# A change to a kernel

A Trainium2 kernel in Tile. Each change is traced through the code before it is run; then its result is given, and at the end why.

## The inputs

From the reference program:

~~~python
D_MODEL = 1024
BATCH = 1
SEQ = 512
DEPTH = 1
ML_HEADS = 4
ML_WIDTH = D_MODEL
ML_HEAD_DIM = ML_WIDTH // ML_HEADS
ML_CHUNK = 64
CONV_WIDTH = 4
FOX_HEADS = 8
FOX_WIDTH = D_MODEL
FOX_HEAD_DIM = FOX_WIDTH // FOX_HEADS
Q_BLOCK = 128
POOL_GROUPS = 4
POOL_WIDTH = D_MODEL
POOL_GROUP_DIM = POOL_WIDTH // POOL_GROUPS
POOL_WINDOWS = (2, 4, 8, 16)
N_BRANCH = 3
EPS = 1e-6
SPLIT_SIZES = ((ML_WIDTH,) * 5 + (ML_HEADS,) * 2 + (FOX_WIDTH,) * 4 + (FOX_HEADS,)
               + (POOL_WIDTH,) * 2 + (N_BRANCH * D_MODEL,))
N_IN = sum(SPLIT_SIZES)
SPLIT_POINTS = tuple(np.cumsum(SPLIT_SIZES)[:-1].tolist())
kernel_name = "hybrid_mlstm_fox_pool_gated"
_first_inputs = setup_inputs
_narrow_inputs = setup_inputs
~~~

The reference program's inputs, by name, type and shape:

~~~text
x: float32 [1, 512, 1024]
norm_g: float32 [1, 1024]
w_in: float32 [1, 1024, 14352]
conv_w: float32 [1, 4, 2048]
ml_bi: float32 [1, 4]
ml_bf: float32 [1, 4]
ml_norm_g: float32 [1, 1024]
fox_bf: float32 [1, 8]
pool_w: float32 [1, 4, 256, 256]
pool_scale: float32 [1, 1024]
w_branch: float32 [1, 3, 1024, 1024]
w_out: float32 [1, 1024, 1024]
final_g: float32 [1024]
~~~

## The kernel

This version passes the check below. Parts that the changes do not touch are left out, as marked.

~~~python
import contextlib
import concourse.bass as bass
import concourse.tile as tile
from concourse import mybir
from concourse.masks import make_identity
F32 = mybir.dt.float32
F32R = mybir.dt.float32r
AF = mybir.ActivationFunctionType
ALU = mybir.AluOpType
AX = mybir.AxisListType
P = 128
S = 512
D = 1024
KT = D // P
NT = S // P
AH = 4
BH = 8
WINDOWS = (2, 4, 8, 16)
# ... lines 19 to 37 stand in the diff
        if g % 2 == 0:
            u += [("pw", g // 2)]
        if g == 0:
            for d in range(KT):
                u += [("g", 0, d), ("wb", 0, d)]
    for hp in range(BH // 2):
        for h in (2 * hp, 2 * hp + 1):
            if h % 2:
                u += [("bv", hp, 0), ("bv", hp, 1)]
            u += [("bq", h), ("bk", h), ("bz", h)]
        if hp == 0:
            for d in range(KT):
                u += [("g", 2, d), ("wb", 2, d)]
    u += [("g", 1, d) for d in range(KT)] + [("wb", 1, d) for d in range(KT)]
    for e in range(2):
        for kp in range(4):
            u += [("wo", e, kp)]
    return u
VG = 2 * P + 16
K0 = (0, 3, 6, 8)
def width(u):
    return (K0[u[1] + 1] - K0[u[1]]) * VG if u[0] == "av0" else D
class Units:
    def __init__(self, nc, pool, w, order):
        self.nc, self.pool, self.w, self.order = nc, pool, w, order
# ... lines 63 to 76 stand in the diff
        self.load(i + 1)
        raw = self.loaded[i]
# ... lines 79 to 88 stand in the diff
        assert i < len(self.ready), what
        self.taken += 1
        return self.ready[i]
    def done(self, n):
# ... lines 93 to 99 stand in the diff
        wp = ctx.enter_context(tc.tile_pool(name="wp", bufs=4))
        wk = ctx.enter_context(tc.tile_pool(name="wk", bufs=11))
        st = ctx.enter_context(tc.tile_pool(name="st", bufs=1))
        sm = ctx.enter_context(tc.tile_pool(name="sm", bufs=4))
        ps = ctx.enter_context(tc.tile_pool(name="ps", bufs=5, space=bass.MemoryType.PSUM))
        dr = ctx.enter_context(tc.tile_pool(name="dr", bufs=1, space=bass.MemoryType.DRAM))
        ctx.enter_context(tc.manual_schedule())
        units = Units(nc, wp, w, plan())
        def work(name, shape=(P, S), dt=F32):
            return wk.tile(list(shape), dt, tag="work", name=name)
        def big(name, shape=(P, D), dt=F32):
            return st.tile(list(shape), dt, tag="big", name=name, bufs=10)
        def mx(name):
            return ps.tile([P, S], F32, tag="mx", name=name, bufs=5)
        def pj(name):
            return ps.tile([P, S], F32, tag="pj", name=name, bufs=3)
        def split(hi, lo, full):
            nc.scalar.copy(out=hi, in_=full)
            nc.vector.tensor_tensor(out=lo, in0=full, in1=hi.bitcast(F32), op=ALU.subtract)
        def mm3(out_, a, b, start, stop):
            ah, al = a
            bh, bl = b
            nc.tensor.matmul(out_, lhsT=ah, rhs=bh, start=start, stop=False)
            nc.tensor.matmul(out_, lhsT=ah, rhs=bl, start=False, stop=False)
# ... lines 124 to 138 stand in the diff
        def rows_rstd(ss, n, name):
            r = sm.tile([P, 1], F32, tag="rstd", name=f"r_{name}")
            nc.scalar.activation(out=r, in_=ss, func=AF.Sqrt, bias=epsc, scale=1.0 / n)
# ... lines 142 to 247 stand in the diff
            vf = st.tile([P, 2 * P], F32, tag="vf", name=f"{what}f{i}", bufs=1)
            uv = []
            def mm(pr):
                if pr == 0:
                    for half in range(2):
                        uv.append([t_.rearrange("p (k c) -> p k c", c=2 * P)
                                   for t_ in units.take(what, i, half)])
                o = pj(f"{what}{i}_{pr}")
                for j in range(2):
                    sl = slice((2 * pr + j) * P, (2 * pr + j + 1) * P)
                    for k in range(KT):
                        wh, wl = uv[k // 4]
                        mm3(o[:, j * 256:(j + 1) * 256], (hT[0][:, k, sl], hT[1][:, k, sl]),
                            (wh[:, k % 4], wl[:, k % 4]), k == 0, k == KT - 1)
                return o
            def evac(pr, o):
                o2 = o.rearrange("p (t c) -> p t c", c=2 * P)
                split(vhi[:, 2 * pr:2 * pr + 2], vlo[:, 2 * pr:2 * pr + 2], o2)
                if pr:
                    nc.scalar.copy(out=vf, in_=o2[:, 1])
# ... lines 268 to 273 stand in the diff
        def gates1():
# ... lines 275 to 283 stand in the diff
            nc.scalar.activation(out=u_, in_=z, func=AF.Abs)
            nc.scalar.activation(out=u_, in_=u_, func=AF.Exp, scale=-1.0)
        def gates2():
            z, lp, u_, w_, r_ = [gr[k] for k in ("z", "lp", "u", "w", "r")]
            nc.vector.tensor_scalar(out=w_, in0=u_, scalar1=1.0, scalar2=None, op0=ALU.add)
            nc.scalar.activation(out=lp, in_=w_, func=AF.Ln)
            nc.vector.scalar_tensor_tensor(out=r_, in0=w_, scalar=-1.0, in1=u_, op0=ALU.add,
                                           op1=ALU.subtract)
            nc.scalar.activation(out=u_, in_=lp, func=AF.Exp, scale=-1.0)
        def gates3():
            n = 72
            z, lp, u_, w_, r_ = [gr[k] for k in ("z", "lp", "u", "w", "r")]
            nc.vector.tensor_tensor(out=r_, in0=r_, in1=u_, op=ALU.mult)
            nc.vector.tensor_tensor(out=r_, in0=lp, in1=r_, op=ALU.subtract)
            lf = w_
# ... lines 299 to 320 stand in the diff
            gr["a4"] = a4
        def gates4():
            tp = mx("tp_a")
            for t in range(NT):
                nc.tensor.transpose(tp[:, t * AH:(t + 1) * AH], gr["a4"][:, t * P:(t + 1) * P],
                                    ident[:AH, :AH])
            nc.vector.tensor_copy(out=aT, in_=tp[:, :NT * AH])
        def ys_tile(name):
            y = big(name, (P, 2, S), F32R)
            return y[:, 0], y[:, 1]
        PM = (slice(0, 512), slice(512, 896), slice(896, 1152))
        def pm_tiles(name):
            hi = st.tile([P, 1152], F32R, tag="pmh", name=f"{name}h", bufs=1)
            lo = st.tile([P, 1152], F32R, tag="pml", name=f"{name}l", bufs=1)
            return ([hi[:, s_] for s_ in PM], [lo[:, s_] for s_ in PM],
                    st.tile([P, P], F32, tag="pmf", name=f"{name}f", bufs=1))
        ysA, ysB, ysC = [], [], []
        def mlstm_head(h):
# ... lines 339 to 341 left out
            def bcast():
                env["nmb"] = nmb = work(f"nmb{h}")
                env["exb"] = exb = sm.tile([P, S], F32, tag="exb", name=f"exb{h}", bufs=1)
                nc.gpsimd.dma_start(out=nmb, in_=rows[h:h + 1, :].partition_broadcast(P))
                nc.gpsimd.dma_start(out=exb, in_=rows[4 + h:5 + h, :].partition_broadcast(P))
            def emat():
                nmb = env["nmb"]
                nmm = work(f"nmm{h}")
                nc.gpsimd.affine_select(out=nmm, in_=nmb, pattern=[[0, NT], [1, P]],
                                        compare_op=ALU.is_ge, fill=NEG, base=0, channel_multiplier=-1)
                e = st.tile([P, 1280], F32, tag="emat", name=f"e{h}", bufs=1)
                env["e"] = [e[:, s_] for s_ in PM] + [e[:, 1152:]]
                for sb in range(NT):
                    s0 = sb * P
                    ac = aT[:, sb * AH + h:sb * AH + h + 1]
                    es = env["e"][sb]
                    if sb < NT - 1:
                        nc.scalar.activation(out=es[:, P:], in_=nmb[:, s0 + P:], func=AF.Exp, bias=ac)
                    nc.scalar.activation(out=es[:, :P], in_=nmm[:, s0:s0 + P], func=AF.Exp, bias=ac)
# ... lines 361 to 367 stand in the diff
                                            scalar2=None, op0=ALU.mult)
                    for j in range(1, 4):
                        nc.vector.scalar_tensor_tensor(
                            out=acc[:, j:], in0=u_[:, :S - j], scalar=col(C_CONV, ci * 4 + 3 - j),
                            in1=acc[:, j:], op0=ALU.mult, op1=ALU.add)
                    accs[nm, c] = acc
                at(0, rest)
                if nm == "ak" and c == 1:
                    at(0, silus)
            def silus():
                for nm in ("aq", "ak"):
                    hi = st.tile([P, 2, S], F32R, tag=f"{nm}h", name=f"{nm}h{h}", bufs=1)
                    lo = st.tile([P, 2, S], F32R, tag=f"{nm}l", name=f"{nm}l{h}", bufs=1)
                    fl = st.tile([P, 2, P], F32, tag=f"{nm}f", name=f"{nm}f{h}", bufs=1)
                    qk[nm] = (hi, lo, fl)
                    for c in range(2):
                        acc = accs[nm, c]
                        nc.scalar.activation(out=acc, in_=acc, func=AF.Silu)
                        split(hi[:, c], lo[:, c], acc)
                        nc.gpsimd.tensor_copy(out=fl[:, c], in_=acc[:, S - P:])
            def scores():
                (qh, ql, qf), (kh, kl, kf) = qk["aq"], qk["ak"]
                os_ = []
                for sb in range(NT):
                    s0 = sb * P
                    o = mx(f"sA{h}_{sb}")
                    if sb < NT - 1:
                        for c in range(2):
                            mm3(o[:, s0:], (kh[:, c, s0:s0 + P], kl[:, c, s0:s0 + P]),
# ... lines 397 to 401 left out
                    os_.append(o)
                env["pm"] = ph, pl, pf = pm_tiles(f"pA{h}")
                for sb in range(NT):
                    e = env["e"][sb]
                    nc.vector.scalar_tensor_tensor(out=pf if sb == NT - 1 else e, in0=os_[sb][:, sb * P:],
                                                   scalar=1.0 / 16.0, in1=e, op0=ALU.mult, op1=ALU.mult)
                for sb in range(NT - 1):
                    split(ph[sb], pl[sb], env["e"][sb])
            def values():
                vhi, vlo, vf = env["v"]
                ph, pl, pf = env["pm"]
                den = mx(f"den{h}")
                for sb in range(NT):
# ... lines 415 to 418 left out
                    else:
                        nc.tensor.matmul(den[:, s0:], lhsT=ones, rhs=pf, start=False, stop=True)
                nums = []
                for c in range(2):
                    num = mx(f"num{h}{c}")
                    cl = slice(c * P, (c + 1) * P)
                    for sb in range(NT):
                        s0 = sb * P
                        if sb < NT - 1:
                            mm3(num[:, s0:], (vhi[:, sb, cl], vlo[:, sb, cl]), (ph[sb], pl[sb]),
                                sb == 0, False)
                        else:
                            nc.tensor.matmul(num[:, s0:], lhsT=vf[:, cl], rhs=pf, start=False, stop=True)
                    nums.append(num)
                dn = work(f"dn{h}")
                nc.scalar.activation(out=dn, in_=den, func=AF.Abs)
                nc.vector.tensor_tensor(out=dn, in0=dn, in1=env["exb"], op=ALU.max)
                nc.vector.reciprocal(out=dn, in_=dn)
                env["hs"] = hs = [work(f"h{h}{c}") for c in range(2)]
                for c in range(2):
                    nc.vector.tensor_tensor(out=hs[c], in0=nums[c], in1=dn, op=ALU.mult)
            def squares():
                hs = env["hs"]
                sq = [work(f"sq{h}{c}") for c in range(2)]
                for c in range(2):
                    nc.scalar.activation(out=sq[c], in_=hs[c], func=AF.Square)
                nc.gpsimd.tensor_tensor(out=sq[0], in0=sq[0], in1=sq[1], op=ALU.add)
                s2 = [work(f"s2{h}{i}", dt=F32R) for i in range(2)]
                split(s2[0], s2[1], sq[0])
                env["s2"] = s2
            def norms():
                sso = mx(f"ss{h}")
                nc.tensor.matmul(sso, lhsT=onesr, rhs=env["s2"][0], start=True, stop=False)
                nc.tensor.matmul(sso, lhsT=onesr, rhs=env["s2"][1], start=False, stop=True)
                rr = work(f"rr{h}")
                nc.scalar.activation(out=rr, in_=sso, func=AF.Sqrt, bias=epsc, scale=1.0 / 256.0)
                nc.vector.reciprocal(out=rr, in_=rr)
                env["rr"] = rr
            def outs():
                for c in range(2):
                    hh = env["hs"][c]
                    nc.vector.tensor_tensor(out=hh, in0=hh, in1=env["rr"], op=ALU.mult)
                    nc.vector.tensor_tensor(out=hh, in0=hh, in1=env["g"][:, c], op=ALU.mult)
# ... lines 462 to 496 stand in the diff
                at(2, squares)
# ... lines 498 to 506 stand in the diff
            wdw = WINDOWS[g]
            tg = "aq" if g % 2 == 0 else "ak"
            env = {}
            def cu(c, o):
                if c == 0:
                    env["dh"] = st.tile([P, 2, S], F32R, tag=f"{tg}h", name=f"dh{g}", bufs=1)
                    env["dl"] = st.tile([P, 2, S], F32R, tag=f"{tg}l", name=f"dl{g}", bufs=1)
                u_, a, b = [work(f"pb{g}{c}{i}", (P, S + PAD)) for i in range(3)]
                nc.gpsimd.memset(u_[:, :PAD], 0.0)
                nc.scalar.copy(out=u_[:, PAD:], in_=o)
                def rest():
                    cur, first, k = u_, 0, 1
                    while k < wdw:
                        nxt = a if cur is not a else b
                        first += k
                        nc.vector.tensor_tensor(out=nxt[:, first:], in0=cur[:, first:],
                                                in1=cur[:, first - k:S + PAD - k], op=ALU.add)
                        cur = nxt
                        k *= 2
                    pre = C_PRE + 15 * g
                    nc.vector.tensor_tensor(out=cur[:, PAD:PAD + wdw - 1], in0=cur[:, PAD:PAD + wdw - 1],
                                            in1=cs[:, pre:pre + wdw - 1], op=ALU.mult)
                    nc.vector.scalar_tensor_tensor(out=cur[:, PAD:], in0=cur[:, PAD:], scalar=1.0 / wdw,
                                                   in1=u_[:, PAD:], op0=ALU.mult, op1=ALU.subtract)
                    split(env["dh"][:, c], env["dl"][:, c], cur[:, PAD:])
                at(0, rest)
            def cz(c, o):
                env["z", c] = z = work(f"cz{g}{c}")
                nc.scalar.activation(out=z, in_=o, func=AF.Silu)
            for c in range(2):
                unit(("cu", 2 * g + c), lambda o, c=c: cu(c, o))
            unit(("cz", 2 * g), lambda o: cz(0, o))
            def mm():
                o = proj("cz", 2 * g + 1)
                if g % 2 == 0:
                    pw[:] = [t_.rearrange("p (g k c) -> p g k c", g=2, k=2)
                             for t_ in units.take("pw", g // 2)]
                env["py"] = []
                for c in range(2):
                    p_ = mx(f"py{g}{c}")
                    cl = slice(c * P, (c + 1) * P)
                    for k in range(2):
                        mm3(p_, (pw[0][:, g % 2, k, cl], pw[1][:, g % 2, k, cl]),
                            (env["dh"][:, k], env["dl"][:, k]), k == 0, k == 1)
                    env["py"].append(p_)
                return o
            def evac(o):
                cz(1, o)
                def rest():
                    for c in range(2):
                        z = env["z", c]
                        nc.vector.scalar_tensor_tensor(out=z, in0=env["py"][c],
                                                       scalar=col(C_PS, 2 * g + c), in1=z,
                                                       op0=ALU.mult, op1=ALU.mult)
                        yh, yl = ys_tile(f"yC{g}{c}")
                        split(yh, yl, z)
                        ysC.append((yh, yl))
                at(0, rest)
            step(mm, evac, 1 if g % 2 == 0 else 2)
        vB = [None]
        def fox_head(h):
            cl = slice((h % 2) * P, (h % 2 + 1) * P)
            tg = "aq" if h % 2 == 0 else "ak"
            env = {}
            def qk_out(c, o):
                if c == 0:
                    env["h"] = st.tile([P, 2, S], F32R, tag=f"{tg}h", name=f"qkh{h}", bufs=1)
                    env["l"] = st.tile([P, 2, S], F32R, tag=f"{tg}l", name=f"qkl{h}", bufs=1)
                    env["f"] = st.tile([P, 2, P], F32, tag=f"{tg}f", name=f"qkf{h}", bufs=1)
                    env["nf"] = sm.tile([P, S], F32, tag="exb", name=f"nfb{h}", bufs=1)
                    nc.gpsimd.dma_start(out=env["nf"], in_=rows[8 + h:9 + h, :].partition_broadcast(P))
                split(env["h"][:, c], env["l"][:, c], o)
                nc.scalar.copy(out=env["f"][:, c], in_=o[:, :P])
            def scores():
                qh, kh = env["h"][:, 0], env["h"][:, 1]
                ql, kl = env["l"][:, 0], env["l"][:, 1]
                os_ = []
                for i in range(NT):
                    n, q0 = (i + 1) * P, i * P
# ... lines 586 to 594 left out
                for i in range(NT):
                    n, q0 = (i + 1) * P, i * P
# ... lines 597 to 614 left out
            def turn():
                env["pm"] = ph, pl, pf = pm_tiles(f"pB{h}")
                for kb in range(NT):
                    q0 = kb * P
                    tp = mx(f"tpB{h}{kb}")
# ... lines 620 to 625 left out
            def values():
                vhi, vlo, vf = vB[0]
                ph, pl, pf = env["pm"]
                o = mx(f"oB{h}")
                for kb in range(NT):
                    q0 = kb * P
# ... lines 632 to 652 left out
        def g_step(n, d):
            def evac(o):
# ... lines 655 to 657 left out
        def wb_step(n, d, ys, first, last):
            def mm():
                hi, lo = [t_.rearrange("p (k c) -> p k c", c=P) for t_ in units.take("wb", n, d)]
                o = pj(f"yb{n}{d}")
                for k in range(KT):
                    mm3(o, (hi[:, k], lo[:, k]), ys[k], k == 0, k == KT - 1)
                return o
            def evac(o):
                g_ = gate[n, d]
                if first:
                    merged[d] = st.tile([P, S], F32, tag="mg", name=f"mg{d}", bufs=8)
# ... lines 669 to 702 left out
        def out_mm(o, t, k, u):
            wh, wl = [u_[:, (k % 2) * S:(k % 2 + 1) * S] for u_ in u]
            tl = slice(t * P, (t + 1) * P)
            mm3(o, (mh[:, k, tl], ml[:, k, tl]), (wh, wl), k == 0, k == KT - 1)
        def half(e, t, o):
            rt = res[t][:, e * S:(e + 1) * S]
            nc.vector.tensor_tensor(out=rt, in0=o, in1=rt, op=ALU.add)
            ss = sm.tile([P, 1], F32, tag="fss", name=f"fss{e}{t}", bufs=8)
            junk = work(f"fsq{e}{t}")
            nc.scalar.activation(out=junk, in_=rt, func=AF.Square, accum_out=ss)
            return rt, ss
        os_ = [mx(f"out0{t}") for t in range(NT)]
        for kp in range(4):
            def mm(kp=kp):
                u = units.take("wo", 0, kp)
                for t in range(NT):
                    for k in (2 * kp, 2 * kp + 1):
                        out_mm(os_[t], t, k, u)
            step(mm)
        for t in range(NT):
            rt, ss = half(0, t, os_[t])
            ss0.append(ss)
            nc.gpsimd.tensor_tensor(out=rt, in0=rt, in1=fgb[:, :S], op=ALU.mult)
        us = [units.take("wo", 1, kp) for kp in range(4)]
        for t in range(NT):
            o = mx(f"out1{t}")
            for k in range(KT):
                out_mm(o, t, k, us[k // 2])
            rt, ss = half(1, t, o)
            sst = sm.tile([P, 1], F32, tag="ss", name=f"fst{t}")
            nc.vector.tensor_tensor(out=sst, in0=ss0[t], in1=ss, op=ALU.add)
            r = rows_rstd(sst, D, f"f{t}")
            nc.vector.scalar_tensor_tensor(out=rt, in0=rt, scalar=r, in1=fgb[:, S:], op0=ALU.mult,
                                           op1=ALU.mult)
            nc.scalar.activation(out=res[t][:, :S], in_=res[t][:, :S], func=AF.Copy, scale=r)
            nc.sync.dma_start(out=out[t * P:(t + 1) * P, S:], in_=rt)
            nc.sync.dma_start(out=out[t * P:(t + 1) * P, :S], in_=res[t][:, :S])
SPLIT = (D,) * 5 + (AH,) * 2 + (D,) * 4 + (BH,) + (D,) * 2 + (3 * D,)
NAMES = ("aq", "ak", "av", "ao", "az", "ai", "af", "bq", "bk", "bv", "bz", "bf", "cu", "cz", "g")
def pack(np, w_in, pool_w, w_branch, w_out):
# ... lines 743 to 746 left out
    units = []
    for u in plan():
        kind = u[0]
        if kind in ("av", "bv"):
            c0 = off[kind] + u[1] * 256
            b = w_in[u[2] * 512:(u[2] + 1) * 512, c0:c0 + 256].reshape(4, P, 256)
        elif kind == "av0":
            k0, k1 = K0[u[1]], K0[u[1] + 1]
            r = slice(k0 * P, k1 * P)
            parts = [w_in[r, off["av"]:off["av"] + 2 * P], w_in[r, off["ai"]:off["ai"] + 2 * AH],
                     w_in[r, off["bf"]:off["bf"] + BH]]
            b = np.concatenate(parts, axis=1).reshape(k1 - k0, P, VG)
        elif kind == "pw":
            b = pool_w[2 * u[1]:2 * u[1] + 2].reshape(4, P, 256)
        elif kind == "wb":
            b = w_branch[u[1]][:, u[2] * P:(u[2] + 1) * P].reshape(KT, P, P)
        elif kind == "wo":
            b = w_out[u[2] * 256:(u[2] + 1) * 256, u[1] * S:(u[1] + 1) * S].reshape(2, P, S)
        else:
            c0 = off[kind] + (u[1] * D + u[2] * P if kind == "g" else u[1] * P)
            b = w_in[:, c0:c0 + P].reshape(KT, P, P)
        units.append(b.transpose(1, 0, 2).reshape(P, -1))
    w = np.zeros((len(units), P, D), np.float32)
    for i, b in enumerate(units):
        w[i, :, :b.shape[1]] = b
    return w
def kernel(x, norm_g, w_in, conv_w, ml_bi, ml_bf, ml_norm_g, fox_bf, pool_w, pool_scale,
           w_branch, w_out, final_g):
    import numpy as np
# ... lines 776 to 781 stand in the diff
    for g, wdw in enumerate(WINDOWS):
        for t in range(wdw - 1):
            cols[:, C_PRE + 15 * g + t] = wdw / (t + 1.0)
    cols[0:AH, C_GB] = ml_bi[0]
    cols[32:32 + AH, C_GB] = ml_bf[0]
# ... lines 787 to 795 stand in the diff
    args = [nc.dram_tensor(n, a.shape, F32, kind="ExternalInput").ap() for n, a in arrays.items()]
    o = nc.dram_tensor("out_y", (S, D), F32, kind="ExternalOutput").ap()
    with tile.TileContext(nc) as tc:
        trunk(tc, *args, o)
    r = run_bass_kernel_spmd(nc, [arrays], core_ids=[0])
    return r.results[0]["out_y"].reshape(1, S, D)
~~~

## The check

Each version is built for the chip and then run in the instruction-level simulator with its race detector on. The run must end, and the outputs must be finite and agree with the reference within bounds. A version can fail by a data race, a semaphore race, a deadlock, NaN or inf, wrong values, a read of memory that it has not written, or a refusal by the build. The simulator fills memory that was never written with NaN and refuses most reads of bytes that still belong to an earlier tile. Tile gives a tile its slot at its first write; tiles of one tag take their slots in the order in which the code first writes them, while other ready work may be reordered; a deadlock over slots is found when the kernel is built.

## Change 1, to the kernel above

~~~diff
--- before.py
+++ after.py
@@ -19,19 +19,19 @@
 EPS = 1e-6
 NEG = -3.0e38
 SLOTS = 4
-WARM = 9
-C_MNG = 0
-C_PS = 8
-C_CONV = 16
-C_PRE = 80
-C_GB = 140
-C_W = 141
+WARM = 13
+C_NG = 0
+C_MNG = 8
+C_PS = 16
+C_CONV = 24
+C_PRE = 88
+C_GB = 148
+C_W = 149
 def plan():
-    u = [("av0", 0), ("av0", 1), ("av0", 2)]
+    u = []
     for h in range(AH):
         u += [("aq", 2 * h), ("aq", 2 * h + 1), ("ak", 2 * h), ("ak", 2 * h + 1)]
-        if h:
-            u += [("av", h, 0), ("av", h, 1)]
+        u += [("av", h, 0), ("av", h, 1)] if h else [("av0", 0), ("av0", 1), ("av0", 2)]
         u += [("az", 2 * h), ("az", 2 * h + 1), ("ao", 2 * h), ("ao", 2 * h + 1)]
     for g in range(4):
         u += [("cu", 2 * g), ("cu", 2 * g + 1), ("cz", 2 * g), ("cz", 2 * g + 1)]
@@ -63,14 +63,19 @@
         self.loaded, self.ready = [], []
         self.taken = 0
         self.free = 0
-    def load(self, n):
+    def load(self, n, parts=1):
         while len(self.loaded) < min(n, len(self.order)):
             i = len(self.loaded)
             raw = self.pool.tile([P, D], F32, tag="wraw", name=f"wraw{i}", bufs=3)
             raw = raw[:, :width(self.order[i])]
-            self.nc.sync.dma_start(out=raw, in_=self.w[i][:, :width(self.order[i])])
             self.loaded.append(raw)
-    def split(self, eng=None):
+            if parts == 1:
+                self.fill(i, 0, 1)
+    def fill(self, i, part, parts):
+        n = width(self.order[i]) // parts
+        sl = slice(part * n, (part + 1) * n)
+        self.nc.sync.dma_start(out=self.loaded[i][:, sl], in_=self.w[i][:, sl])
+    def split(self, parts=1):
         nc, i = self.nc, len(self.ready)
         if i >= len(self.order):
             return
@@ -79,10 +84,17 @@
         n = width(self.order[i])
         hi = self.pool.tile([P, D], F32R, tag="whi", name=f"whi{i}", bufs=SLOTS)[:, :n]
         lo = self.pool.tile([P, D], F32R, tag="wlo", name=f"wlo{i}", bufs=SLOTS)[:, :n]
-        nc.scalar.copy(out=hi, in_=raw)
-        (eng or nc.vector).tensor_tensor(out=lo, in0=raw, in1=hi.bitcast(F32), op=ALU.subtract)
         self.ready.append((hi, lo))
-        self.load(i + 3)
+        def part(j):
+            sl = slice(j * n // parts, (j + 1) * n // parts)
+            nc.scalar.copy(out=hi[:, sl], in_=raw[:, sl])
+            nc.vector.tensor_tensor(out=lo[:, sl], in0=raw[:, sl], in1=hi[:, sl].bitcast(F32),
+                                    op=ALU.subtract)
+        if parts > 1:
+            return part
+        part(0)
+        if i >= SLOTS:
+            self.load(i + 3)
     def take(self, *what):
         i = self.taken
         assert self.order[i] == what, (i, self.order[i], what)
@@ -93,7 +105,7 @@
         self.free += n
         while len(self.ready) < min(self.free + SLOTS, len(self.order)):
             self.split()
-def trunk(tc, x, w, cols, ng, fg, out):
+def trunk(tc, x, xt_in, w, cols, fg, out):
     nc = tc.nc
     with contextlib.ExitStack() as ctx:
         const = ctx.enter_context(tc.tile_pool(name="const", bufs=1))
@@ -124,15 +136,16 @@
             nc.tensor.matmul(out_, lhsT=al, rhs=bh, start=False, stop=stop)
         todo = {}
         now = [0]
-        def at(delay, fn):
-            todo.setdefault(now[0] + delay, []).append(fn)
+        def at(delay, fn, late=False):
+            todo.setdefault(now[0] + delay, ([], []))[late].append(fn)
         def step(mm, evac=None, used=1):
             o = mm()
             if evac:
                 evac(o)
             units.done(used)
-            for fn in todo.pop(now[0], []):
-                fn()
+            while any(todo.get(now[0], ())):
+                here = todo[now[0]]
+                (here[0] or here[1]).pop(0)()
             now[0] += 1
         def col(base, i, n=P):
             return cs[:n, base + i:base + i + 1]
@@ -142,106 +155,110 @@
             r2 = sm.tile([P, 1], F32, tag="rstd", name=f"r2_{name}")
             nc.vector.reciprocal(out=r2, in_=r)
             return r2
+        cs = const.tile([P, C_W], F32, tag="cs", name="cs")
+        nc.scalar.dma_start(out=cs, in_=cols)
+        xT = [st.tile([P, S], F32, tag="mg", name=f"xT{k}", bufs=8) for k in range(KT)]
         xs = []
-        for t in range(NT):
+        def x_load(t):
             xt = big(f"x{t}")
             nc.sync.dma_start(out=xt, in_=x[t * P:(t + 1) * P, :])
             xs.append(xt)
-            units.load(min(t + 1, 3))
+        units.load(1, 2)
+        for k in range(KT):
+            if k in (0, 2):
+                units.fill(0, k // 2, 2)
+            if k == 4:
+                units.load(2)
+            nc.sync.dma_start(out=xT[k], in_=xt_in[k])
         epsc = const.tile([P, 1], F32, tag="eps", name="epsc")
         nc.gpsimd.memset(epsc, EPS)
         ones = const.tile([P, P], F32, tag="ones", name="ones")
         nc.gpsimd.memset(ones, 1.0)
-        grow = big("grow", (1, D))
-        nc.gpsimd.dma_start(out=grow, in_=ng)
-        cs = const.tile([P, C_W], F32, tag="cs", name="cs")
-        nc.gpsimd.dma_start(out=cs, in_=cols)
         warm = sm.tile([P, 1], F32, tag="warm", name="warm", bufs=1)
         nc.scalar.activation(out=warm, in_=epsc, func=AF.Sqrt)
         ident = const.tile([P, P], F32, tag="ident", name="ident")
         make_identity(nc, ident)
         onesr = const.tile([P, P], F32R, tag="onesr", name="onesr")
         nc.gpsimd.memset(onesr.bitcast(F32), 1.0)
-        gt = big("gt", (P, NT, 72))
-        nc.gpsimd.memset(gt, 0.0)
-        gon = big("gr_ones", (72, S))
-        nc.gpsimd.memset(gon, 1.0)
-        wps = pj("warm_ps")
-        for i in range(WARM):
+        wps = mx("warm_ps")
+        for _ in range(WARM):
             nc.tensor.matmul(wps[:, :P], lhsT=ones, rhs=ones, start=True, stop=True)
-        gb = [mx(f"gb{e}") for e in range(2)]
-        for e in range(2):
-            nc.tensor.matmul(gb[e], lhsT=ones[:1, :], rhs=grow[:, e * S:(e + 1) * S], start=True,
-                             stop=True)
         hT = [st.tile([P, KT, S], F32R, tag=f"hT{i}", name=f"hT{i}", bufs=1) for i in range(2)]
-        hn = [big(f"hn{t % 2}_{t}") if t < 2 else None for t in range(NT)]
-        v0 = (st.tile([P, NT, 2 * P], F32R, tag="vhi", name="av0hi", bufs=1),
-              st.tile([P, NT, 2 * P], F32R, tag="vlo", name="av0lo", bufs=1),
-              st.tile([P, 2 * P], F32, tag="vf", name="av0f", bufs=1))
-        rst = {}
+        hg = [big(f"hg{k}", (P, 2, S), F32R) for k in range(KT)]
+        hG = [[hg[k][:, i] for k in range(KT)] for i in range(2)]
+        def g_split(k):
+            hi, lo = hg[k][:, 0], hg[k][:, 1]
+            nc.scalar.activation(out=hi, in_=xT[k], func=AF.Copy, scale=col(C_NG, k))
+            nc.vector.scalar_tensor_tensor(out=lo, in0=xT[k], scalar=col(C_NG, k), in1=hi.bitcast(F32),
+                                           op0=ALU.mult, op1=ALU.subtract)
+        rcol = const.tile([P, NT], F32, tag="rcol", name="rcol")
+        rB = const.tile([P, S], F32, tag="rB", name="rB")
         def x_square(t):
-            if hn[t] is None:
-                hn[t] = big(f"hn{t}")
             ss = sm.tile([P, 1], F32, tag="ss", name=f"ss{t}")
-            nc.scalar.activation(out=hn[t], in_=xs[t], func=AF.Square, accum_out=ss)
-            rst[t] = rows_rstd(ss, D, f"x{t}")
-        def x_norm(t, e):
-            el = slice(e * S, (e + 1) * S)
-            nc.vector.scalar_tensor_tensor(out=hn[t][:, el], in0=xs[t][:, el], scalar=rst[t],
-                                           in1=gb[e], op0=ALU.mult, op1=ALU.mult)
-            tp = pj(f"tp{t}_{e}")
-            for j in range(4):
-                k = e * 4 + j
-                nc.tensor.transpose(tp[:, j * P:(j + 1) * P], hn[t][:, k * P:(k + 1) * P], ident)
-            return tp
-        def x_split(t, e, tp):
-            tp4 = tp.rearrange("p (k c) -> p k c", c=P)
-            hi, lo = [h_[:, e * 4:e * 4 + 4, t * P:(t + 1) * P] for h_ in hT]
-            split(hi, lo, tp4)
-        def v0_mm(t, us):
-            o = mx(f"av0_{t}")[:, :VG]
-            sl = slice(t * P, (t + 1) * P)
-            for k in range(KT):
-                j = k // 3
-                mm3(o, (hT[0][:, k, sl], hT[1][:, k, sl]),
-                    (us[j][0][:, k - K0[j]], us[j][1][:, k - K0[j]]), k == 0, k == KT - 1)
-            return o
-        def v0_out(t, o):
-            vhi, vlo, vf = v0
-            split(vhi[:, t], vlo[:, t], o[:, :2 * P])
-            for c, k, w_ in ((0, 0, AH), (AH, 32, AH), (2 * AH, 64, BH)):
-                nc.vector.tensor_copy(out=gt[:, t, k:k + w_], in_=o[:, 2 * P + c:2 * P + c + w_])
-            if t == NT - 1:
-                nc.scalar.copy(out=vf, in_=o[:, :2 * P])
-        us = []
+            nc.scalar.activation(out=xs[t], in_=xs[t], func=AF.Square, accum_out=ss)
+            r = sm.tile([P, 1], F32, tag="rstd", name=f"r_x{t}")
+            nc.scalar.activation(out=r, in_=ss, func=AF.Sqrt, bias=epsc, scale=1.0 / D)
+            nc.vector.reciprocal(out=rcol[:, t:t + 1], in_=r)
+        def r_rows():
+            dg = work("rdiag")[:, :S]
+            for t in range(NT):
+                nc.vector.tensor_scalar(out=dg[:, t * P:(t + 1) * P], in0=ident, scalar1=rcol[:, t:t + 1],
+                                        scalar2=None, op0=ALU.mult)
+            o = mx("rB_ps")
+            for t in range(NT):
+                sl = slice(t * P, (t + 1) * P)
+                nc.tensor.matmul(o[:, sl], lhsT=ones, rhs=dg[:, sl], start=True, stop=True)
+            nc.scalar.copy(out=rB, in_=o)
+        def h_norm(k):
+            f = work(f"hn{k}")
+            nc.vector.scalar_tensor_tensor(out=f, in0=xT[k], scalar=col(C_NG, k), in1=rB, op0=ALU.mult,
+                                           op1=ALU.mult)
+            split(hT[0][:, k], hT[1][:, k], f)
+        first = [units.split(2)]
+        first[0](0)
+        g_split(0)
+        g_split(1)
+        first[0](1)
+        units.load(2)
+        g_split(2)
+        g_split(3)
+        first.append(units.split(2))
+        first[1](0)
+        first[1](1)
+        for k in range(4, KT):
+            g_split(k)
+        x_load(0)
+        units.load(3)
+        x_load(1)
         x_square(0)
-        for t in range(NT):
-            if t < 3:
-                units.split(nc.gpsimd)
-                us.append([t_.rearrange("p (k c) -> p k c", c=VG) for t_ in units.take("av0", t)])
-            tps = [x_norm(t, e) for e in range(2)]
-            if t + 1 < NT:
-                x_square(t + 1)
-            for e in range(2):
-                x_split(t, e, tps[e])
-            if t >= 2:
-                o = v0_mm(t - 2, us)
-                v0_out(t - 2, o)
-        for t in (2, 3):
-            if t == 2:
-                units.split()
-            o = v0_mm(t, us)
-            if t == 3:
-                units.done(3)
-            v0_out(t, o)
-        def proj(*what):
+        x_load(2)
+        units.split()
+        x_square(1)
+        x_load(3)
+        units.load(4)
+        x_square(2)
+        x_square(3)
+        units.split()
+        def proj(*what, raw=False):
             hi, lo = [t_.rearrange("p (k c) -> p k c", c=P) for t_ in units.take(*what)]
             o = pj("_".join(str(s) for s in what))
+            h = hG if raw else [[h_[:, k] for k in range(KT)] for h_ in hT]
             for k in range(KT):
-                mm3(o, (hi[:, k], lo[:, k]), (hT[0][:, k, :], hT[1][:, k, :]), k == 0, k == KT - 1)
+                mm3(o, (hi[:, k], lo[:, k]), (h[0][k], h[1][k]), k == 0, k == KT - 1)
             return o
-        def unit(what, evac):
-            step(lambda: proj(*what), evac)
+        def unit(what, evac, raw=False):
+            step(lambda: proj(*what, raw=raw), evac)
+        def pair0():
+            ws = []
+            for c in range(2):
+                ws.append([t_.rearrange("p (k c) -> p k c", c=P) for t_ in units.take("aq", c)])
+            os_ = [mx(f"aq_{c}") for c in range(2)]
+            for kh in range(2):
+                for c in range(2):
+                    for k in range(4 * kh, 4 * kh + 4):
+                        mm3(os_[c], (ws[c][0][:, k], ws[c][1][:, k]), (hG[0][k], hG[1][k]), k == 0,
+                            k == KT - 1)
+            return os_
         def v_steps(what, i):
             vhi = st.tile([P, NT, 2 * P], F32R, tag="vhi", name=f"{what}hi{i}", bufs=1)
             vlo = st.tile([P, NT, 2 * P], F32R, tag="vlo", name=f"{what}lo{i}", bufs=1)
@@ -268,6 +285,36 @@
             step(lambda: mm(0), lambda o: evac(0, o), 0)
             step(lambda: mm(1), lambda o: evac(1, o), 2)
             return vhi, vlo, vf
+        def v0_steps():
+            vhi = st.tile([P, NT, 2 * P], F32R, tag="vhi", name="av0hi", bufs=1)
+            vlo = st.tile([P, NT, 2 * P], F32R, tag="vlo", name="av0lo", bufs=1)
+            vf = st.tile([P, 2 * P], F32, tag="vf", name="av0f", bufs=1)
+            gt = work("gt", (P, NT, 72))
+            gr["gt"] = gt
+            def mm():
+                nc.gpsimd.memset(gt, 0.0)
+                us = [[t_.rearrange("p (k c) -> p k c", c=VG) for t_ in units.take("av0", j)]
+                      for j in range(3)]
+                for t in range(NT):
+                    o = mx(f"av0_{t}")
+                    sl = slice(t * P, (t + 1) * P)
+                    for k in range(KT):
+                        j = k // 3
+                        mm3(o[:, :VG], (hG[0][k][:, sl], hG[1][k][:, sl]),
+                            (us[j][0][:, k - K0[j]], us[j][1][:, k - K0[j]]), k == 0, k == KT - 1)
+                    r = rcol[:, t:t + 1]
+                    nc.scalar.activation(out=vhi[:, t], in_=o[:, :2 * P], func=AF.Copy, scale=r)
+                    nc.vector.scalar_tensor_tensor(out=vlo[:, t], in0=o[:, :2 * P], scalar=r,
+                                                   in1=vhi[:, t].bitcast(F32), op0=ALU.mult,
+                                                   op1=ALU.subtract)
+                    for c, k, w_ in ((0, 0, AH), (AH, 32, AH), (2 * AH, 64, BH)):
+                        nc.vector.tensor_scalar(out=gt[:, t, k:k + w_],
+                                                in0=o[:, 2 * P + c:2 * P + c + w_], scalar1=r,
+                                                scalar2=None, op0=ALU.mult)
+                    if t == NT - 1:
+                        nc.scalar.activation(out=vf, in_=o[:, :2 * P], func=AF.Copy, scale=r)
+            step(mm, None, 3)
+            return vhi, vlo, vf
         rows = dr.tile([16, S], F32, tag="rows", name="rows")
         aT = const.tile([P, NT * AH], F32, tag="aT", name="aT")
         gr = {}
@@ -275,9 +322,12 @@
             n = 72
             o = mx("gates")[:n]
             for t in range(NT):
-                nc.tensor.transpose(o[:, t * P:(t + 1) * P], gt[:, t], ident)
-            for k in ("z", "lp", "u", "w", "r"):
-                gr[k] = big(f"gr_{k}", (n, S))
+                nc.tensor.transpose(o[:, t * P:(t + 1) * P], gr["gt"][:, t], ident)
+            for tag, n0, n1, sz in (("pmh", "z", "lp", 1152), ("pml", "u", "w", 1152),
+                                    ("emat", "r", "gon", 1280)):
+                t_ = st.tile([P, sz], F32, tag=tag, name=f"gr_{n0}", bufs=1)
+                gr[n0], gr[n1] = t_[:n, :S], t_[:n, S:2 * S]
+            nc.gpsimd.memset(gr["gon"], 1.0)
             z, lp, u_, w_, r_ = [gr[k] for k in ("z", "lp", "u", "w", "r")]
             nc.vector.tensor_scalar(out=z, in0=o, scalar1=cs[:n, C_GB:C_GB + 1], scalar2=None,
                                     op0=ALU.add)
@@ -299,22 +349,22 @@
             nc.vector.scalar_tensor_tensor(out=lf, in0=z, scalar=0.0, in1=r_, op0=ALU.min,
                                            op1=ALU.subtract)
             csum = lp
-            nc.vector.tensor_tensor_scan(out=csum, data0=gon[:n], data1=lf, initial=0.0, op0=ALU.mult,
+            nc.vector.tensor_tensor_scan(out=csum, data0=gr["gon"], data1=lf, initial=0.0, op0=ALU.mult,
                                          op1=ALU.add)
             nc.vector.tensor_scalar(out=w_[64:72], in0=csum[64:72], scalar1=-1.0, scalar2=None,
                                     op0=ALU.mult)
             nc.gpsimd.dma_start(out=rows[8:16], in_=w_[64:72])
-            b4 = big("gr_b4", (AH, S))
+            b4 = u_[:AH]
             nc.vector.tensor_copy(out=b4, in_=csum[32:36])
-            a4 = big("gr_a4", (AH, S))
+            a4 = z[:AH]
             nc.vector.tensor_tensor(out=a4, in0=z[:AH], in1=b4, op=ALU.subtract)
             m4 = r_[:AH]
             nc.vector.tensor_tensor_scan(out=m4, data0=a4, data1=a4, initial=0.0, op0=ALU.max,
                                          op1=ALU.max)
-            nm = u_[:AH]
+            nm = csum[:AH]
             nc.vector.tensor_scalar(out=nm, in0=m4, scalar1=-1.0, scalar2=None, op0=ALU.mult)
             nc.gpsimd.dma_start(out=rows[0:4], in_=nm)
-            mt = z[:AH]
+            mt = b4
             nc.vector.tensor_tensor(out=mt, in0=b4, in1=m4, op=ALU.add)
             nc.scalar.activation(out=mt, in_=mt, func=AF.Exp, scale=-1.0)
             nc.gpsimd.dma_start(out=rows[4:8], in_=mt)
@@ -361,7 +411,10 @@
             def conv(nm, c, o):
                 ci = (0 if nm == "aq" else 8) + 2 * h + c
                 u_ = work(f"cu{nm}{h}{c}")
-                nc.scalar.copy(out=u_, in_=o)
+                if h:
+                    nc.scalar.copy(out=u_, in_=o)
+                else:
+                    nc.vector.tensor_tensor(out=u_, in0=o, in1=rB, op=ALU.mult)
                 def rest():
                     acc = work(f"cv{nm}{h}{c}")
                     nc.vector.tensor_scalar(out=acc, in0=u_, scalar1=col(C_CONV, ci * 4 + 3),
@@ -462,35 +515,52 @@
                     yh, yl = ys_tile(f"yA{h}{c}")
                     split(yh, yl, hh)
                     ysA.append((yh, yl))
+            def scaled(o, name):
+                if h:
+                    return o
+                u_ = work(name)
+                nc.vector.tensor_tensor(out=u_, in0=o, in1=rB, op=ALU.mult)
+                return u_
             def zgate(c, o):
                 if c == 0:
                     env["g"] = st.tile([P, 2, S], F32, tag="gA", name=f"gA{h}", bufs=1)
-                nc.scalar.activation(out=env["g"][:, c], in_=o, func=AF.Silu)
+                nc.scalar.activation(out=env["g"][:, c], in_=scaled(o, f"azs{c}"), func=AF.Silu)
             def ogate(c, o):
                 sg = work(f"sg{h}{c}")
-                nc.scalar.activation(out=sg, in_=o, func=AF.Sigmoid)
+                nc.scalar.activation(out=sg, in_=scaled(o, f"aos{c}"), func=AF.Sigmoid)
                 nc.vector.scalar_tensor_tensor(out=env["g"][:, c], in0=sg, scalar=col(C_MNG, 2 * h + c),
                                                in1=env["g"][:, c], op0=ALU.mult, op1=ALU.mult)
             if h == 0:
-                env["v"] = v0
+                def start():
+                    r_rows()
+                    for c in range(2):
+                        conv("aq", c, env["q0"][c])
+                def mm0():
+                    env["q0"] = pair0()
+                step(mm0, None, 2)
+                at(0, start)
+                unit(("ak", 0), lambda o: at(0, lambda: conv("ak", 0, o)), raw=True)
+                unit(("ak", 1), lambda o: conv("ak", 1, o), raw=True)
                 at(0, gates1)
                 at(1, gates2)
                 at(2, gates3)
                 at(3, gates4)
                 at(3, bcast)
-                at(5, emat)
-                at(6, scores)
-                at(8, values)
-                at(9, squares)
-                at(10, norms)
-                at(11, outs)
+                at(4, emat)
+                at(5, scores)
+                at(7, values)
+                at(8, squares)
+                at(9, norms)
+                at(10, outs, late=True)
+                for i in range(4):
+                    at(i, lambda i=i: (h_norm(2 * i), h_norm(2 * i + 1)))
+                env["v"] = v0_steps()
             else:
-                at(0, bcast)
-                at(1, emat)
-            for nm in ("aq", "ak"):
-                for c in range(2):
-                    unit((nm, 2 * h + c), lambda o, nm=nm, c=c: conv(nm, c, o))
-            if h:
+                at(2 if h == 1 else 0, bcast)
+                at(3 if h == 1 else 1, emat)
+                for nm in ("aq", "ak"):
+                    for c in range(2):
+                        unit((nm, 2 * h + c), lambda o, nm=nm, c=c: conv(nm, c, o))
                 at(1, scores)
                 env["v"] = v_steps("av", h)
                 at(1, values)
@@ -498,9 +568,9 @@
                 at(3, norms)
                 at(4, outs)
             for c in range(2):
-                unit(("az", 2 * h + c), lambda o, c=c: zgate(c, o))
+                unit(("az", 2 * h + c), lambda o, c=c: zgate(c, o), raw=h == 0)
             for c in range(2):
-                unit(("ao", 2 * h + c), lambda o, c=c: ogate(c, o))
+                unit(("ao", 2 * h + c), lambda o, c=c: ogate(c, o), raw=h == 0)
         PAD = 16
         pw = [None, None]
         def pool_group(g):
@@ -776,6 +846,7 @@
     import concourse.bacc as bacc
     from concourse.bass_utils import run_bass_kernel_spmd
     cols = np.zeros((P, C_W), np.float32)
+    cols[:, C_NG:C_NG + 8] = norm_g[0].reshape(8, P).T
     cols[:, C_MNG:C_MNG + 8] = ml_norm_g[0].reshape(8, P).T
     cols[:, C_PS:C_PS + 8] = pool_scale[0].reshape(8, P).T
     cols[:, C_CONV:C_CONV + 64] = conv_w[0].reshape(4, 16, P).transpose(2, 1, 0).reshape(P, 64)
@@ -787,9 +858,9 @@
     cols[64:64 + BH, C_GB] = fox_bf[0]
     arrays = {
         "x_in": np.ascontiguousarray(x[0]),
+        "x_turned": np.ascontiguousarray(x[0].T).reshape(KT, P, S),
         "w_units": pack(np, w_in[0], pool_w[0], w_branch[0], w_out[0]),
         "cols": cols,
-        "norm_g_in": np.ascontiguousarray(norm_g).reshape(1, D),
         "final_g_in": np.ascontiguousarray(final_g).reshape(1, D),
     }
     nc = bacc.Bacc("TRN2", target_bir_lowering=False, num_devices=1)
~~~

### Trace

1. Hunks in order.
   - Constants: `WARM` becomes 13, `C_NG` takes columns 0-7, and the other bases move by 8 up to `C_W = 149`. `plan()` puts `av0` after head 0's `aq`/`ak`.
   - `Units`: `load(parts)`, `fill`, and a two-part `split` (tags `wraw`, `whi`, `wlo`).
   - `at`/`step`: a late list and a draining loop.
   - Prologue: `xT` on tag `mg`, `hg` on tag `big`, new consts `rcol` and `rB`, and a matmul broadcast of the row scale.
   - `pair0`, `v0_steps`, raw `proj`; the gate rows move into `pmh`, `pml`, `emat`.
   - Head 0's evacuations scale by `rB`; head 1's `bcast`/`emat` are delayed.
   - Host: `x_turned` and `norm_g` in `cols`.

2. Host side. `trunk(tc, x, xt_in, w, cols, fg, out)` meets arrays x_in, x_turned, w_units, cols, final_g in that order. `x[0].T` is [1024, 512], reshaped (8, 128, 512), so `xt_in[k]` is [128, 512] like `xT[k]`. `C_PRE` 88 + 60 = 148 = `C_GB`, and `C_W` is 149. These agree.

3. Weight slots. Order indices: aq 0,1; ak 2,3; av0 4,5,6; az 7,8; ao 9,10. The prologue makes 4 entries ready, equal to `SLOTS`. raw3 is loaded after raw0's two parts are written as reads. `done(2)` after `pair0` gives ready = 6: split 4 issues `load(5)`, reads raw4, then `load(7)`. `done` for ak0 gives 7, for ak1 gives 8. `units.take("av0", j)` needs ready ≥ 7: met. whi4 replaces whi0, last read in `pair0`. `fill` with parts = 2 covers columns 0:512 and 512:1024, and both are issued before `first[0](0)`. Closed.

4. Does tag `big` lock up? Eight `hg` plus four `x` make 12 tiles on 10 slots. `g_split` writes hg0..hg7 first, then x0 and x1 take the last two. `x_load(2)` stands after `x_square(0)`, x0's last access; `x_load(3)` stands after `x_square(1)`. Slots come from a pool of free slots, so x2 takes x0's. If slots rotated strictly, x2 would wait for hg0, read until `ao`, while `ao` waits on evacuations that need `rB`: a cycle. The stated free pool closes this.

5. `x_square` now overwrites `xs[t]`. Is xs needed for the residual? The lines that fill `res` are left out. The old kernel could not have held four x tiles beside eight `ysA` tiles on ten slots until `wb` 0 reads them, so `res` is evidently a fresh load; `x` remains an argument.

6. `rB`. `rdiag` holds `ident` scaled by `rcol[:, t]`; ones.T @ rdiag puts token j's scale on every partition. Four single-matmul groups share the bank rB_ps. The Trainium skill's PSUM page says that `first_mm` clears bits and not data, so the earlier columns survive. `rcol`'s four columns are all written before. `pair0` interleaves two groups, but in separate `mx` banks. Closed.

7. Step numbering. Step 0 is `pair0`. At step 1, todo holds `start` and then `conv("ak",0)`; each appends `rest`, which the while loop drains. Step 2 is ak1, followed by `silus`. With now = 3: gates1 3, gates2 4, gates3 5, gates4 and bcast 6, emat 7, scores 8, values 10, squares 11, norms 12, outs 13 (late). `h_norm` covers k = 0..7 in steps 3-6. `v0_steps` runs its matmuls in step 3, before gates1, so `gr["gt"]` is set and written. az are 4,5 and ao 6,7. Head 1's aq begins at step 8, when `hT` is complete.

8. One-buffer tags. Head 1's `bcast` is 10, queued after head 0's `values` (10), so exb is read first. emat1 is 11, after scores0 at 8. silus1 at 11 replaces aq/ak tiles read at 8. vhi1 is first written at 12, after values0 at 10. zgate1 is 14; outs0 at 13 reads `gA` before. scores1 at 13 takes `pmh` after values0. No order is inverted.

9. Gate rows in borrowed tiles. z|lp and u|w take 1024 of 1152 columns; r|gon 1024 of 1280. `b4 = u_[:AH]` is written after u's last use in `r_`. `a4 = z[:AH]` is in place after lf used z. `nm = csum[:AH]` overwrites rows 0-3, while rows 32-35 and 64-71 are already consumed. `mt = b4` comes after a4's subtract. `a4` is read in gates4 (step 6); `pmh` is retaken at 8. `gon` is memset before the scan. Closed.

10. Work slots (11). The worst printed point is squares0 in step 11: head 1's three accs, one u, nmb1, hs0 twice make 7; sq twice makes 9. sq[1] frees after the add, then s2 brings 10. nmm1 follows after sq[0] frees: 10. No lock. PSUM `mx`: five av0/gates tiles are evacuated in turn; scores use four.

11. Operands. `scalar_tensor_tensor` with `in0=o` has one PSUM input and SBUF `rB` or `vhi`. GpSimd memsets only SBUF. `AF.Copy` with a column scale is plain affine. Algebra: hG is x·g; conv, v0, az and ao multiply by the token scale before the nonlinearity, and gates use r-scaled gt. Values agree.

12. Space. Printed tags in bytes: wraw 12288, whi+wlo 32768, work 11·2112 = 23232, big 40960, hT 32768, mg 16384, aq/ak h/l 16384, their f 2048, v 9216, pm 9728, emat 5120, gA 4096, exb 2048, square consts 1536, cs 608, aT 64, rB 2048, small columns about 640. The sum is about 211936. The limit is about 212,800 bytes, leaving about 900 for left-out tags, whose sizes cannot be set down. The growth is `rB`, `rcol` and eight columns, about 2.1 KiB.

13. Weighing. No printed line gives a race, an unwritten read or a wrong value. The riskiest new access is x2's load into a full `big` tag, closed by `x_square(0)` before it. The remaining doubt is SBUF space, then that slot choice. A pass is forecast.

Verdict before the run: it passes the check (chance of passing: 77 in 100).

### Result

The version passed the check.

## Why change 1 passed

A near version deadlocked:

~~~text
DeadlockException: Deadlock detected!
Tile x2_173 (needed by I-174, InstDMACopy from kernel.py::163) is waiting for a slot of tag 'big' of pool 'st' (bufs=10); all of that tag's slots are held by hg0_129, hg1_130, hg2_131, hg3_132, hg4_133, hg5_134, hg6_135, hg7_136, x0_167, x1_171.
If the tiles on a line above must be live at the same time, raise bufs= for their tag or give some of them another tag.
  line 864, in kernel: with tile.TileContext(nc) as tc:
~~~

From that version to this one:

~~~diff
--- before.py
+++ after.py
@@ -94,5 +94,6 @@
             return part
         part(0)
-        self.load(i + 3)
+        if i >= SLOTS:
+            self.load(i + 3)
     def take(self, *what):
         i = self.taken
@@ -229,8 +230,14 @@
         x_load(0)
         units.load(3)
-        for t in range(1, NT):
-            x_load(t)
-            if t == 2:
-                units.load(4)
+        x_load(1)
+        x_square(0)
+        x_load(2)
+        units.split()
+        x_square(1)
+        x_load(3)
+        units.load(4)
+        x_square(2)
+        x_square(3)
+        units.split()
         def proj(*what, raw=False):
             hi, lo = [t_.rearrange("p (k c) -> p k c", c=P) for t_ in units.take(*what)]
@@ -526,6 +533,4 @@
             if h == 0:
                 def start():
-                    for t in range(NT):
-                        x_square(t)
                     r_rows()
                     for c in range(2):
~~~

Tag `big` has ten slots. The eight `hg` tiles take their slots first, and x0 and x1 take the last two. The `hg` tiles stay in use until the raw `ao` units, so x2 can only take a slot freed by an x tile. `x_square(0)` holds x0's only read, and here it is coded before `x_load(2)`. `x_square(1)` likewise precedes `x_load(3)`. Each later load can therefore reuse a freed slot.

In the near version all four `x_load` calls stood together, and the squares stood inside `start`. The message lists exactly hg0 to hg7, x0 and x1 as holders while x2 waits.

`start` runs after `units.done(2)`. That call asks for splits whose weight loads, from raw3 on, are on `nc.sync` behind x2, and whose scalar copies precede `x_square(0)`. This is the likely cycle, since the message names only the slot wait.

The passing order also puts `units.load(4)` and the last `units.split()` so that no scalar copy ahead of `x_square(0)` or `x_square(1)` needs a load queued behind x2 or x3.

The rule comes from the message and from Tile's order of first writes: a slot's last reader must be able to run before the next tile's first write.

On a chip. No chip run of this version is shown, and a pass in the simulator leaves that open.

The trace in hindsight. The forecast was right. Step 4 decided it: `x_load(2)` stands after `x_square(0)`, and the near version shows the deadlock without that order. One detail of step 11 is false: with `in0=o` and `rB` the code uses `tensor_tensor`, and only the `vhi` case is `scalar_tensor_tensor`; its count of one PSUM input holds for both. Recounted: ten slots, twelve tiles, seven units needed by `av0`, and 211936 bytes for the listed terms.

Step 4 did not walk the `nc.sync` and scalar queues. There raw0 to raw2 are loaded before x2, and raw3's split follows `x_square(3)`, which also matters.

Step 5 inferred from slot counts, with the lines left out, that `res` is loaded afresh, and step 12 could not size left-out tags. The pass settles both doubts for the check: the build found space, and the outputs agreed. It also settles the free-pool assumption for x2. Strict rotation was not run.

To carry over. When tiles of one tag outnumber its slots, list the holders at each new tile's first write, then check that one holder's last read is able to run before that write. Check too that nothing ahead of that read on its engine waits for a load queued behind the new tile.
